# A change to a kernel

A Trainium2 kernel in Tile. Each change is traced through the code before it is run; then its result is given, and at the end why.

## The inputs

From the reference program:

~~~python
D_MODEL = 1024
BATCH = 1
SEQ = 128
DEPTH = 1
DEC_BATCH = 1
DEC_SEQ = 1024
PAST_LEN = 128
GRID_W = 64
HEAD_DIM = 64
ATTN_WIDTH = D_MODEL // 2
N_Q_HEADS = ATTN_WIDTH // HEAD_DIM
N_KV_HEADS = N_Q_HEADS // 4
KV_GROUP = N_Q_HEADS // N_KV_HEADS
AXIS_DIM = HEAD_DIM // 2
ROPE_THETA = 10000.0
ATTN_SCALE = HEAD_DIM ** -0.5
Q_BLOCK = 128
MLSTM_WIDTH = D_MODEL - ATTN_WIDTH
MLSTM_HEADS = 4
MLSTM_DK = MLSTM_WIDTH // MLSTM_HEADS
MLSTM_DV = MLSTM_DK
CHUNK = 128
D_FF = -(-8 * D_MODEL // (3 * 256)) * 256
EPS = 1e-6
F32 = jnp.float32
SPLIT_WIDTHS = [N_Q_HEADS * HEAD_DIM, N_KV_HEADS * HEAD_DIM, N_KV_HEADS * HEAD_DIM,
                MLSTM_WIDTH, MLSTM_WIDTH, MLSTM_WIDTH, MLSTM_WIDTH, 4 * MLSTM_HEADS]
N_IN = sum(SPLIT_WIDTHS)
SPLIT_POINTS = [int(v) for v in np.cumsum(SPLIT_WIDTHS)[:-1]]
kernel_name = 'hybrid_gqa_mlstm_diffusion_step'
_drawn_inputs = setup_inputs
def setup_inputs(seed: int = 0) -> dict:
    key = jax.random.key(seed)
    ks = jax.random.split(key, 24)
    nrm = lambda k, shape, s=1.0: jax.random.normal(k, shape, F32) * s
    base_gate = jnp.array([0.0, 1.0, 0.0, 1.0], F32)[:, None] * jnp.linspace(3.0, 6.0, MLSTM_HEADS, dtype=F32)[None, :]
    return {
        'x_prompt': nrm(ks[0], (BATCH, SEQ, D_MODEL)),
        'x_sample': nrm(ks[1], (DEC_BATCH, DEC_SEQ, D_MODEL)),
        'cache_k': nrm(ks[2], (DEC_BATCH, DEPTH, PAST_LEN, N_KV_HEADS, HEAD_DIM)),
        'cache_v': nrm(ks[3], (DEC_BATCH, DEPTH, PAST_LEN, N_KV_HEADS, HEAD_DIM)),
        'state_C': nrm(ks[4], (DEC_BATCH, DEPTH, 2, MLSTM_HEADS, MLSTM_DK, MLSTM_DV), 0.1),
        'state_n': nrm(ks[5], (DEC_BATCH, DEPTH, 2, MLSTM_HEADS, MLSTM_DK), 0.1),
        'state_m': nrm(ks[6], (DEC_BATCH, DEPTH, 2, MLSTM_HEADS), 0.5),
        'c': nrm(ks[7], (DEC_BATCH, D_MODEL)),
        'c_ctx': nrm(ks[8], (D_MODEL,)),
        'w_ada': nrm(ks[9], (DEPTH, D_MODEL, 6 * D_MODEL), 0.5 * D_MODEL ** -0.5),
        'b_ada': nrm(ks[10], (DEPTH, 6 * D_MODEL), 0.02),
        'norm1_w': 1.0 + nrm(ks[11], (DEPTH, D_MODEL), 0.05),
        'w_in': nrm(ks[12], (DEPTH, D_MODEL, N_IN), D_MODEL ** -0.5),
        'gate_bias': base_gate + nrm(ks[13], (DEPTH, 4, MLSTM_HEADS), 0.1),
        'q_norm_w': 1.0 + nrm(ks[14], (DEPTH, HEAD_DIM), 0.05),
        'k_norm_w': 1.0 + nrm(ks[15], (DEPTH, HEAD_DIM), 0.05),
        'mlstm_norm_w': 1.0 + nrm(ks[16], (DEPTH, MLSTM_WIDTH), 0.05),
        'w_out': nrm(ks[17], (DEPTH, D_MODEL, D_MODEL), D_MODEL ** -0.5),
        'norm2_w': 1.0 + nrm(ks[18], (DEPTH, D_MODEL), 0.05),
        'w_gu': nrm(ks[19], (DEPTH, D_MODEL, 2 * D_FF), D_MODEL ** -0.5),
        'w_down': nrm(ks[20], (DEPTH, D_FF, D_MODEL), D_FF ** -0.5),
        'final_norm_w': 1.0 + nrm(ks[21], (D_MODEL,), 0.05),
    }
def setup_inputs(seed=0):
    import zlib
    import numpy as np
    out = dict(_drawn_inputs(seed))
    spreads = {}
    factors = {'cache_k': 8.0,
     'cache_v': 8.0,
     'state_C': 8.0,
     'state_n': 8.0,
     'state_m': 8.0,
     'q_norm_w': 8.0,
     'mlstm_norm_w': 8.0,
     'norm2_w': 3.832}
    for name, (base, spread) in spreads.items():
        noise = np.random.default_rng([zlib.crc32(name.encode()), seed]).standard_normal(out[name].shape)
        drawn = base * np.exp(spread * noise) if base else spread * noise
        out[name] = __import__('jax').numpy.asarray(drawn.astype(out[name].dtype))
    for name, factor in factors.items():
        out[name] = (out[name] * factor).astype(out[name].dtype)
    return out
~~~

## The kernel

This version passes the check below. Parts that the changes do not touch are left out, as marked.

~~~python
import math
from contextlib import ExitStack
import concourse.bass as bass
import concourse.tile as tile
from concourse import mybir
from concourse._compat import with_exitstack
F32 = mybir.dt.float32
F32R = mybir.dt.float32r
F16 = mybir.dt.float16
BF16 = mybir.dt.bfloat16
I32 = mybir.dt.int32
AF = mybir.ActivationFunctionType
ALU = mybir.AluOpType
AX = mybir.AxisListType
PSUM = bass.MemoryType.PSUM
DRAM = bass.MemoryType.DRAM
P = 128
D = 1024
KD = D // P
NB = 9
NBL = 8
TOK = NB * P
NQ = 8
NKV = 2
HD = 64
NH = 4
N_IN = 2832
D_FF = 2816
NF = D_FF // P
EPS = 1e-6
CB = 3
NCH = NB // CB
CT = CB * P
GROUPS = [(0, 4), (4, 4), (8, 4), (12, 5), (17, 5)]
LAST = [(0, 5), (5, 5), (10, 4), (14, 4), (18, 4)]
PAIRS = [(0, 1), (2, 3), (4,), (5, 6), (7, 8)]
QFIRST = [(0, 1), (2,), (3,)]
QREST = [(4,), (5,), (6,), (7,), (8,)]
@with_exitstack
def hybrid_step(ctx: ExitStack, tc: tile.TileContext, I: dict, O: dict):
# ... lines 41 to 47 left out
    def nm(s):
        uid[0] += 1
        return f"{s}_{uid[0]}"
    def weave(main, side, n_main, n_side):
        due = 0.0
        for _ in main:
            due += n_side / n_main
            while due >= 1.0:
                next(side, None)
                due -= 1.0
    def emit(gen):
        for _ in gen:
            pass
    def chain(*gens):
        for g in gens:
            for v in g:
                yield v
    def xrow(b):
        if b == 0:
            return I["x_prompt"][0]
        return I["x_sample"][0, (b - 1) * P : b * P, :]
    def yrow(b):
        if b == 0:
            return O["y_prompt"][0]
        return O["y_sample"][0, (b - 1) * P : b * P, :]
# ... lines 73 to 77 left out
    cp = ctx.enter_context(tc.tile_pool(name="cp", bufs=1, reuse_waits="tile"))
    wp = ctx.enter_context(tc.tile_pool(name="wp", bufs=1, reuse_waits="tile"))
    drp = ctx.enter_context(tc.tile_pool(name="drp", bufs=1, space=DRAM, reuse_waits="tile"))
    es_b = ExitStack()
    psum = {"mm": es_b.enter_context(tc.tile_pool(name="pB", bufs=4, space=PSUM, reuse_waits="tile"))}
    def bank():
        return psum["mm"].tile([P, 512], F32, name=nm("mm"), tag="mm")
    q_d = [drp.tile([P, 512], F32, name=f"q_d{b}") for b in range(NB)]
    hm_d = drp.tile([TOK, 512], F32, name="hm_d")
    g_d = drp.tile([2, 2, D], F32, name="g_d")
    x1_d = [drp.tile([P, D], F32, name=f"x1_d{i}") for i in range(CB)]
    ident = cp.tile([P, P], F32, name="ident")
    dma(ident, I["k_ident"])
    def transpose(out, in_, n=P):
        nc.tensor.transpose(out, in_, ident[:n, :n])
    def bc(ap, axis, shape):
        return ap.unsqueeze(axis).to_broadcast(shape)
    def rsqrt(tp, ss, n, inv, cap=24):
        v = tp.tile([P, cap], F32, name=nm("rv"), tag="rv", bufs=2)[:, :n]
        y = tp.tile([P, cap], F32, name=nm("ry"), tag="ry", bufs=2)[:, :n]
        t = tp.tile([P, cap], F32, name=nm("rt"), tag="rt", bufs=2)[:, :n]
        h = tp.tile([P, cap], I32, name=nm("rh"), tag="rh", bufs=2)[:, :n]
        dve.tensor_scalar(out=v, in0=ss, scalar1=inv, scalar2=EPS, op0=ALU.mult, op1=ALU.add)
        dve.tensor_scalar(out=h, in0=v.bitcast(I32), scalar1=1, scalar2=None, op0=ALU.logical_shift_right)
        dve.tensor_scalar(out=y.bitcast(I32), in0=h, scalar1=-1, scalar2=0x5F3759DF, op0=ALU.mult, op1=ALU.add)
        for _ in range(3):
            dve.tensor_tensor(out=t, in0=y, in1=y, op=ALU.mult)
            dve.scalar_tensor_tensor(out=t, in0=t, scalar=-0.5, in1=v, op0=ALU.mult, op1=ALU.mult)
            dve.scalar_tensor_tensor(out=y, in0=t, scalar=1.5, in1=y, op0=ALU.add, op1=ALU.mult)
        return y
    def sub(out, full, hi, eng):
        (dve if eng == "dve" else pool).tensor_tensor(out=out, in0=full, in1=hi, op=ALU.subtract)
    lo_count = [0]
    def load_piece(srcs, shape, dve_every=3):
        a, b = shape
        n = a * b
        def view(t):
            return t[:, :n].rearrange("p (a b) -> p a b", b=b)
        raw = wp.tile([P, 1024], F32, name=nm("raw"), tag="raw", bufs=2)
        hi = wp.tile([P, 1024], F32R, name=nm("whi"), tag="whi", bufs=5)
        lo = wp.tile([P, 1024], F32R, name=nm("wlo"), tag="wlo", bufs=5)
# ... lines 119 to 125 left out
    scale1 = cp.tile([P, KD, 2], F32, name="scale1")
    shift1 = cp.tile([P, KD, 2], F32, name="shift1")
    scale2 = cp.tile([P, KD, 2], F32, name="scale2")
    shift2 = cp.tile([P, KD, 2], F32, name="shift2")
    sil = cp.tile([P, KD, 2], F32, name="sil")
    bcol = cp.tile([P, 48], F32, name="bcol")
    ncol = cp.tile([P, 16], F32, name="ncol")
    vsc = cp.tile([P, 4], F32, name="vsc")
    es_a = ExitStack()
    pA = es_a.enter_context(tc.tile_pool(name="pA", bufs=4, space=PSUM, reuse_waits="tile"))
    def bankA():
        return pA.tile([P, 512], F32, name=nm("wi"), tag="wi")
    es1 = ExitStack()
    gp = es1.enter_context(tc.tile_pool(name="gp", bufs=1, reuse_waits="tile"))
    QT = gp.tile([P, 4, P], F32, name="QT")
    NM3 = gp.tile([P, 2, P], BF16, name="NM3")
    decb = gp.tile([P, P], F32, name="decb")
    maskb = gp.tile([P, 2, P], BF16, name="maskb")
    identb = gp.tile([P, P], BF16, name="identb")
    selb = gp.tile([P, 36], BF16, name="selb")
    es0 = ExitStack()
    p0 = es0.enter_context(tc.tile_pool(name="p0", bufs=1, reuse_waits="tile"))
    es_w = ExitStack()
    awp = es_w.enter_context(tc.tile_pool(name="awp", bufs=1, side="right", reuse_waits="tile"))
    crow = p0.tile([16, P], F32, name="crow")
    nc.scalar.dma_start(crow[0:8, :], I["c_ctx"].rearrange("(k p) -> k p", p=P))
    nc.scalar.dma_start(crow[8:16, :], I["c"][0].rearrange("(k p) -> k p", p=P))
    brow = p0.tile([48, P], F32, name="brow")
    nc.scalar.dma_start(brow, I["b_ada"][0].rearrange("(k p) -> k p", p=P))
    nrow = p0.tile([16, P], F32, name="nrow")
# ... lines 156 to 158 left out
    for n in range(2):
        for k in range(KD):
            aw = awp.tile([P, D], F32, name=f"aw0_{n}_{k}")
# ... lines 162 to 164 left out
    for b in range(NB):
        x_t = p0.tile([P, D], F32, name=f"x{b}")
# ... lines 167 to 170 left out
    cT = p0.tile([P, 16], F32, name="cT")
# ... lines 172 to 177 left out
    thc = p0.tile([P, 16], F32, name="thc")
# ... lines 179 to 183 left out
    def cols_from_rows(out, n, j, r2):
        ps = bank()
        for k in range(4):
            transpose(ps[:, 2 * k : 2 * k + 2], r2[:, k * P : (k + 1) * P], 2)
        dve.tensor_tensor(out=out[:, 4 * j : 4 * j + 4, :], in0=ps[:, 0:8].rearrange("p (k c) -> p k c", c=2),
                          in1=bc(bcol[:, n * KD + 4 * j : n * KD + 4 * j + 4], 2, [P, 4, 2]), op=ALU.add)
    def finish_scale(out, w0):
        dve.tensor_scalar(out=out, in0=out, scalar1=1.0, scalar2=None, op0=ALU.add)
        dve.tensor_tensor(out=out, in0=out, in1=bc(ncol[:, w0 : w0 + KD], 2, [P, KD, 2]), op=ALU.mult)
    for n, out in ((0, shift1), (1, scale1)):
# ... lines 194 to 197 left out
        for j in range(2):
            r2 = p0.tile([2, 512], F32, name=nm("r20"), tag="r20", bufs=2)
# ... lines 200 to 203 left out
    hp = ctx.enter_context(tc.tile_pool(name="hp", bufs=1, side="right", reuse_waits="tile"))
    hTh = [hp.tile([P, KD, CT], F32R, name=f"hTh{c}", tag=f"b{2 * c}") for c in range(NCH)]
    hTl = [hp.tile([P, KD, CT], F32R, name=f"hTl{c}", tag=f"b{2 * c + 1}") for c in range(NCH)]
    es_h = ExitStack()
    kvp = es_h.enter_context(tc.tile_pool(name="kvp", bufs=1, side="right", reuse_waits="tile"))
    kall = kvp.tile([P, 10, NKV, HD], F32, name="kall")
    vall = kvp.tile([P, 10, NKV, HD], F32, name="vall")
    G = kvp.tile([P, 2, P], F32, name="G")
    gbias = kvp.tile([P, 16], F32, name="gbias")
    for c in range(NCH):
        ssx = p0.tile([P, CB], F32, name=f"ssx{c}")
        for i in range(CB):
            jk = p0.tile([P, D], BF16, name=nm("jk"), tag="jk", bufs=2)
            act(jk, xs[c * CB + i], AF.Square, accum_out=ssx[:, i : i + 1])
        rs = rsqrt(p0, ssx, CB, 1.0 / D)
        for i in range(CB):
# ... lines 220 to 222 left out
            for half in range(2):
# ... lines 224 to 227 left out
                full = p0.tile([P, 4, P], F32, name=nm("full"), tag="full", bufs=3)
# ... lines 229 to 241 left out
    ones2 = cp.tile([P, 2, 2], F32R, name="ones2")
    onesf = cp.tile([P, 2, 2], F32, name="onesf")
# ... lines 244 to 247 left out
    def ada_rest(adp):
        def a2(dt=F32):
            return adp.tile([P, 512], dt, name=nm("a2"), tag="a2", bufs=5)
        for n in (2, 3, 4, 5):
            for j in range(2):
                accs = [adp.tile([P, 512], F32, name=nm("acc"), tag=f"acc{c}", bufs=1) for c in range(2)]
# ... lines 254 to 280 left out
                else:
# ... lines 282 to 284 left out
                    if n == 5:
                        dve.tensor_scalar(out=r2, in0=r2, scalar1=0.5, scalar2=None, op0=ALU.mult)
                    dma(g_d[0 if n == 2 else 1, :, j * 512 : (j + 1) * 512], r2)
            if n == 4:
                finish_scale(scale2, KD)
            yield
    def linear_tok(pieces, c0, n, evac, groups=PAIRS, new=bankA):
        for grp in groups:
            banks = [new() for _ in grp]
            for k in range(KD):
                wh, wl = pieces[k // 2]
                for ps, b in zip(banks, grp):
                    c, i = divmod(b, CB)
                    sl = slice(i * P, (i + 1) * P)
                    ah, al = hTh[c][:, k, sl], hTl[c][:, k, sl]
# ... lines 300 to 311 left out
    for j in range(4):
        rows = w_in[2 * j * P : (2 * j + 2) * P, :].rearrange("(a p) n -> p a n", p=P)
        kvg.append(load_piece([
            (lambda v: v[:, :, 0:256], rows[:, :, 512:768]),
            (lambda v: v[:, :, 256:272], rows[:, :, 2816:2832]),
        ], (2, 272), 2))
    def evac_kvg(b, ps):
        bi = 9 if b == 0 else b - 1
        nc.scalar.copy(kall[:, bi], ps[:, 0:128].rearrange("p (h d) -> p h d", d=HD))
        nc.scalar.copy(vall[:, bi], ps[:, 128:256].rearrange("p (h d) -> p h d", d=HD))
        dve.tensor_tensor(
            out=Gv[:, :, :, 4 * b : 4 * b + 4],
            in0=ps[:, 256:272].rearrange("p (d t h) -> p d t h", d=2, t=2),
            in1=gbias.rearrange("p (d t h) -> p d t h", d=2, t=2), op=ALU.add)
    emit(linear_tok(kvg, 0, 272, evac_kvg))
    def gate_work(mlp):
        def g1(name, dt=F32, rows=P):
            return mlp.tile([P, P + 1], dt, name=name, tag="cs", bufs=18)[0:rows, 0:P]
        one = g1("one")
        dve.memset(one, 1.0)
        m0 = g1("m0", rows=1)
        dma(m0[:, 0:8], I["state_m"].rearrange("a b d h -> (a b) (d h)"))
        for d in range(2):
# ... lines 335 to 349 left out
        ga, gb_, gc, gd = g1("ga"), g1("gb"), g1("gc"), g1("gd")
        act(ga, fT, AF.Abs)
        act(ga, ga, AF.Exp, scale=-1.0)
        dve.tensor_scalar(out=gb_, in0=ga, scalar1=1.0, scalar2=None, op0=ALU.add)
        act(gc, gb_, AF.Ln)
        act(gd, gc, AF.Exp, scale=-1.0)
        dve.scalar_tensor_tensor(out=ga, in0=gb_, scalar=1.0, in1=ga, op0=ALU.subtract, op1=ALU.subtract)
        dve.tensor_tensor(out=ga, in0=ga, in1=gd, op=ALU.mult)
# ... lines 358 to 367 left out
        ends = g1("ends")[:, 0:2]
        for i, t in enumerate((bs, cm)):
            dve.tensor_copy(ends[0:64, i : i + 1], t[0:64, 127:128])
            dve.tensor_copy(ends[64:128, i : i + 1], t[64:128, 0:1])
# ... lines 372 to 375 left out
        transpose(ps[0:1, P : 2 * P], ends[:, 1:2])
        be, ae = g1("be", rows=1), g1("ae", rows=1)
        dve.tensor_copy(be, ps[0:1, 0:P])
        dve.tensor_copy(ae, ps[0:1, P : 2 * P])
        d0 = g1("d0", rows=1)
        Me = g1("Me", rows=1)
        Mp = g1("Mp", rows=1)
        sm = g1("sm", rows=1)
        for t in (d0, Me, Mp, sm):
            dve.memset(t, 0.0)
        def blk(t, d, lo, hi):
            return t[:, d * 64 + 4 * lo : d * 64 + 4 * hi]
        def blkh(t, d, h):
            v = t[:, d * 64 : d * 64 + 36].rearrange("p (b h) -> p b h", h=4)[:, 1:9, h]
            return v if d == 0 else v[:, ::-1]
        dve.tensor_copy(blk(d0, 0, 2, 9), blk(be, 0, 1, 8))
        dve.tensor_copy(blk(d0, 1, 1, 8), blk(be, 1, 2, 9))
# ... lines 393 to 402 left out
        for d in range(2):
            dma(O["new_state_m"][0, 0, d : d + 1, :], blk(sm, d, 0, 1))
        dec = g1("dec", rows=1)
        dve.tensor_tensor(out=dec, in0=Mp, in1=Me, op=ALU.subtract)
        act(dec, dec, AF.Exp)
        for _ in range(8):
            yield
# ... lines 410 to 419 left out
        NM = g1("NM")
        dve.tensor_scalar(out=NM, in0=cm, scalar1=-1.0, scalar2=None, op0=ALU.mult)
        qw_, qi_, qe_ = g1("qw_"), g1("qi_"), g1("qe_")
        act(qw_, ai, AF.Exp, bias=nMe)
        act(qi_, NM, AF.Exp, bias=mcol[:, 0:1])
        dve.tensor_tensor(out=qe_, in0=NM, in1=bs, op=ALU.subtract)
        act(qe_, qe_, AF.Exp)
        parts = [g1(f"nmp{i}", BF16) for i in range(3)]
        dve.tensor_copy(parts[0], NM)
# ... lines 429 to 436 left out
        ps = bank()
        for i, t in enumerate((ai, qw_, qi_, qe_)):
            transpose(ps[:, i * P : (i + 1) * P], t)
        dve.tensor_copy(QT, ps.rearrange("p (t x) -> p t x", t=4))
        yield
    def square_pieces(src):
        return [load_piece([(full_view, src[2 * j * P : (2 * j + 2) * P, :].rearrange("(a p) n -> p a n", p=P))], (2, 512))
                for j in range(4)]
    def norm_rope(qp, cc, ss, x, nb, nh, w, rb):
        skip = nb - (rb[1] - rb[0])
        n = nb * nh
        sq = qp.tile([P, 1024], F32, name=nm("nr0"), tag="nr0", bufs=1)[:, 0 : n * HD].rearrange("p (h d) -> p h d", d=HD)
        xf = x.rearrange("p b h d -> p (b h) d")
        act(sq, xf, AF.Square)
        ssum = qp.tile([P, 20], F32, name=nm("nrs"), tag="nrs", bufs=2)[:, :n]
        dve.tensor_reduce(out=ssum, in_=sq, axis=AX.X, op=ALU.add)
        r = rsqrt(qp, ssum, n, 1.0 / HD)
        pool.tensor_tensor(out=xf, in0=xf, in1=bc(r, 2, [P, n, HD]), op=ALU.mult)
        if skip:
# ... lines 456 to 458 left out
        t2 = qp.tile([P, 1024], F32, name=nm("nr1"), tag="nr0", bufs=1)[:, 0 : n * HD].rearrange("p (b h d) -> p b h d", b=nb, d=HD)
        for i, b in enumerate(range(rb[0], rb[1])):
            s4 = ss[:, b, :].rearrange("p (a f) -> p a f", a=2)
            x4 = x[:, skip + i].rearrange("p h (a f) -> p h a f", a=2)
            t4 = t2[:, skip + i].rearrange("p h (a f) -> p h a f", a=2)
            for f in range(2):
                dve.tensor_tensor(
# ... lines 466 to 470 left out
        pool.tensor_tensor(out=x[:, skip:], in0=x[:, skip:], in1=bc(cc[:, rb[0] : rb[1], :], 2, [P, m, nh, HD]), op=ALU.mult)
        dve.tensor_tensor(out=x[:, skip:], in0=x[:, skip:], in1=t2[:, skip:], op=ALU.add)
    def k_work(qp, cc, ss, kw):
        norm_rope(qp, cc, ss, kall[:, 9:10], 1, NKV, kw, (0, 0))
# ... lines 475 to 480 left out
        qone = qp.tile([1, P], F32, name="qone")
        dve.memset(qone, 1.0)
        vm = qp.tile([P, 4], F32, name="vm")
# ... lines 484 to 488 left out
        v1 = qp.tile([1, 4], F32, name="v1")
# ... lines 490 to 500 left out
    def evac_q(qp, cc, ss, qw):
        held = {}
        def evac(b, ps):
            grp = next(g for g in QFIRST + QREST if b in g)
            if b == grp[0]:
                held["t"] = qp.tile([P, 2, NQ, HD], F32, name=nm("qraw"), tag="qraw", bufs=2)
            qr = held["t"]
            nc.scalar.copy(qr[:, b - grp[0]], ps.rearrange("p (h d) -> p h d", d=HD))
            if b == grp[-1]:
                nb = len(grp)
                norm_rope(qp, cc, ss, qr[:, 0:nb], nb, NQ, qw, (max(grp[0], 1) - 1, grp[-1]))
                for i, bb in enumerate(grp):
                    dma(q_d[bb], qr[:, i].rearrange("p h d -> p (h d)"))
        return evac
    mlp = es1.enter_context(tc.tile_pool(name="mlp", bufs=1, reuse_waits="tile"))
    mwh = mlp.tile([P, 512], F32, name="mwh")
    dma(mwh, I["mlstm_norm_w"][0:1, :].to_broadcast([P, 512]))
    dve.tensor_scalar(out=mwh, in0=mwh, scalar1=0.5, scalar2=None, op0=ALU.mult)
    def qcol(i, d, b, h):
        c = d * 64 + b * 4 + h
        return QT[:, i, c : c + 1]
    MB = 9
    def head_pieces(h):
        pieces = []
        for j in range(4):
            rows = w_in[2 * j * P : (2 * j + 2) * P, 768:2816].rearrange("(a p) (t g n) -> p a t g n", p=P, t=4, g=NH)
            pieces.append(load_piece(
                [((lambda v, a=a: v[:, a, :].rearrange("p (t n) -> p t n", t=4)), rows[:, a, :, h, :]) for a in range(2)],
                (2, 512)))
        return pieces
    def head_project(h, st):
        pieces = head_pieces(h)
        st["q"] = [None] * NCH
        st["b"] = [None] * NB
        def evac(b, ps):
            kt = mlp.tile([P, P], F32, name=nm("kt"), tag="kt", bufs=MB)
            act(kt, ps[:, 0:P], AF.Copy, scale=P ** -0.5)
            va = mlp.tile([P, P + 1], F32, name=nm("va"), tag="va", bufs=MB)
            dve.tensor_copy(va[:, 0:P], ps[:, P : 2 * P])
            pool.memset(va[:, P : P + 1], 1.0)
            th = mlp.tile([P, P], F32, name=nm("th"), tag="th", bufs=2)
            act(th, ps[:, 2 * P : 3 * P], AF.Tanh, scale=0.5)
            so = mlp.tile([P, P], F32, name=nm("so"), tag="so", bufs=MB)
            dve.scalar_tensor_tensor(out=so, in0=th, scalar=1.0, in1=mwh[:, h * P : (h + 1) * P], op0=ALU.add, op1=ALU.mult)
            pt = bank()
            transpose(pt[:, 0:P], kt)
            kT = mlp.tile([P, P], F32, name=nm("kT"), tag="kT", bufs=MB)
            nc.scalar.copy(kT, pt[:, 0:P])
            st["b"][b] = (kT, kt, va, so)
        def q_group(cs):
# ... lines 551 to 558 left out
            for ps, c in zip(banks, cs):
                qT = mlp.tile([P, CT], F32, name=nm("qT"), tag="qTm", bufs=2 * NCH)
                dve.tensor_copy(qT, ps[:, 0:CT])
                st["q"][c] = qT
        yield from q_group((0, 1))
        yield from q_group((2,))
        yield from linear_tok(pieces, P, 3 * P, evac)
    def head_mlstm(h, st):
        blocks = st["b"]
        states = {}
        for d in range(2):
            order = list(range(1, NB)) if d == 0 else list(range(NBL, 0, -1))
            c0 = mlp.tile([P, P + 1], F32, name=nm("cs"), tag="cs", bufs=18)
            dma(c0[:, 0:P], I["state_C"][0, 0, d, h])
            dma(c0[:, P : P + 1], I["state_n"][0, 0, d, h].rearrange("(p o) -> p o", o=1))
            states[d, order[0]] = c0
            def weighted(b):
                wv = mlp.tile([P, P + 1], F32, name=nm("wv"), tag="wv", bufs=2)
                dve.tensor_scalar(out=wv, in0=blocks[b][2], scalar1=qcol(1, d, b, h), scalar2=None, op0=ALU.mult)
                return wv
# ... lines 579 to 581 left out
            for j, b in enumerate(seq):
# ... lines 583 to 585 left out
                if j + 2 < NBL:
                    ahead.append(weighted(seq[j + 2]))
                cn = mlp.tile([P, P + 1], F32, name=nm("cs"), tag="cs", bufs=18)
                if b == 0:
                    dve.tensor_copy(cn, pc[:, 0 : P + 1])
                    dma(O["new_state_C"][0, 0, d, h], cn[:, 0:P])
                    dma(O["new_state_n"][0, 0, d, h].rearrange("(p o) -> p o", o=1), cn[:, P : P + 1])
                else:
                    col = d * 64 + b * 4 + h
                    dve.scalar_tensor_tensor(out=cn, in0=states[d, b], scalar=decb[:, col : col + 1], in1=pc[:, 0 : P + 1],
# ... lines 596 to 598 left out
        hm = mlp.tile([P, NB, P], F32, name=nm("hm"), tag="hm", bufs=1)
        ssh = mlp.tile([P, NB], F32, name=nm("ssh"), tag="ssh", bufs=1)
        def weights(b):
            qTb = st["q"][b // CB][:, b % CB * P : (b % CB + 1) * P]
            pd = bank()
            mm(pd[:, 0:P], blocks[b][0], qTb, start=True, stop=True)
# ... lines 605 to 607 left out
            dt = mlp.tile([P, 2, P], F32, name=nm("dt"), tag="dt", bufs=2)
            for d in range(2):
                act(dt[:, d], pd[:, (d + 1) * P : (d + 2) * P], AF.Exp, bias=qcol(0, d, b, h))
            sd = mlp.tile([P, 2, P], F32, name=nm("sd"), tag="sd", bufs=2)
            dve.tensor_tensor(out=sd, in0=bc(pd[:, 0:P], 1, [P, 2, P]), in1=dt, op=ALU.mult)
# ... lines 613 to 615 left out
        for b in range(NB):
            qTb, sd = ahead.pop(0)
            _, _, va, so = blocks[b]
            nu = mlp.tile([P, 2, P + 1], F32, name=nm("nu"), tag="nu", bufs=2)
            if b + 1 < NB:
                ahead.append(weights(b + 1))
            yield
            if b > 0:
# ... lines 624 to 626 left out
                it = mlp.tile([P, 2, P + 1], F32, name=nm("it"), tag="it", bufs=1)
                for d in range(2):
                    act(it[:, d], pm[:, d * 256 : d * 256 + P + 1], AF.Copy, scale=qcol(2, d, b, h))
            yield
            pn = bank()
# ... lines 632 to 634 left out
            if b > 0:
                dve.tensor_tensor(out=nu, in0=pnv, in1=it, op=ALU.add)
            else:
                dve.tensor_copy(nu, pnv)
            dn = mlp.tile([P, 2], F32, name=nm("dn"), tag="dn", bufs=3)
# ... lines 640 to 647 left out
            jk = mlp.tile([P, P], BF16, name=nm("jkh"), tag="jkh", bufs=1)
            act(jk, hm[:, b, :], AF.Square, accum_out=ssh[:, b : b + 1])
            pool.tensor_tensor(out=hm[:, b, :], in0=hm[:, b, :], in1=so, op=ALU.mult)
            yield
        r = rsqrt(mlp, ssh, NB, 1.0 / P)
        pool.tensor_tensor(out=hm, in0=hm, in1=bc(r, 2, [P, NB, P]), op=ALU.mult)
        dma(hm_d[:, h * P : (h + 1) * P].rearrange("(b p) n -> p b n", p=P), hm)
        yield
    def beside(*sides):
        due = [0.0] * len(sides)
        while True:
            for i, (g, rate) in enumerate(sides):
                due[i] += rate
                while due[i] >= 1.0:
                    next(g, None)
                    due[i] -= 1.0
            yield
    es_r = ExitStack()
    ada = ada_rest(es_r.enter_context(tc.tile_pool(name="adp", bufs=1, side="right", reuse_waits="tile")))
    sts = [{} for _ in range(NH)]
    gates = gate_work(mlp)
    weave(head_project(0, sts[0]), beside((gates, 0.55), (ada, 0.4)), 56, 56)
    emit(gates)
    scan = head_mlstm(0, sts[0])
    weave(head_project(1, sts[1]), beside((scan, 1.1), (ada, 0.4)), 56, 56)
    emit(scan)
    scan = head_mlstm(1, sts[1])
    weave(head_project(2, sts[2]), beside((scan, 1.1), (ada, 0.55)), 56, 56)
    emit(scan)
    emit(ada)
    es_r.close()
    es_r = ExitStack()
    qp = es_r.enter_context(tc.tile_pool(name="qp", bufs=1, side="right", reuse_waits="tile"))
    qw = qp.tile([P, HD], F32, name="qw")
    kw = qp.tile([P, HD], F32, name="kw")
# ... lines 683 to 685 left out
    def tables(w):
        cc = qp.tile([P, NBL, HD], F32, name=nm("cc"), tag="cc")
        ss = qp.tile([P, NBL, HD], F32, name=nm("ss"), tag="ss")
        dma(cc, I["k_cos"].rearrange("(b p) d -> p b d", p=P))
        dma(ss, I["k_sin"].rearrange("(b p) d -> p b d", p=P))
        pool.tensor_tensor(out=cc, in0=cc, in1=bc(w, 1, [P, NBL, HD]), op=ALU.mult)
        s5 = ss.rearrange("p b (a g f) -> p b a g f", a=2, g=2)
        w4 = w.rearrange("p (a g f) -> p a g f", a=2, g=2)
        for g in range(2):
            pool.tensor_tensor(out=s5[:, :, :, g], in0=s5[:, :, :, g], in1=bc(w4[:, :, 1 - g], 1, [P, NBL, 2, 16]), op=ALU.mult)
        return cc, ss
    cc, ss = tables(kw)
    kwork = k_work(qp, cc, ss, kw)
    scan = head_mlstm(2, sts[2])
    weave(head_project(3, sts[3]), beside((scan, 1.1), (kwork, 0.3)), 56, 56)
    emit(scan)
    emit(kwork)
    scan = head_mlstm(3, sts[3])
    cc, ss = tables(qw)
    w_q = square_pieces(w_in[:, 0:512])
    ev_q = evac_q(qp, cc, ss, qw)
    weave(linear_tok(w_q, 0, 512, ev_q, QFIRST), scan, 24, 66)
    emit(scan)
    es1.close()
    es_a.close()
    es_b.close()
    big = [hp.tile([P, KD * CT], F32R, name=f"kst{kv}", tag=f"b{kv}") for kv in range(NKV)]
    kst = [t[:, 0 : 2 * (NB + 1) * P].rearrange("p (t n) -> p t n", t=2) for t in big]
    mix_spare = [t[:, 2 * (NB + 1) * P :].rearrange("p (k x) -> p k x", k=4) for t in big]
    def key_stacks():
        for grp in ((0, 1, 2, 3), (4, 5, 6, 7), (8, 9)):
            cs = slice(grp[0] * P, (grp[-1] + 1) * P)
            n = len(grp) * P
            ps = bank()
            for j, i in enumerate(grp):
                transpose(ps[:, j * P : (j + 1) * P], kall[:, i].rearrange("p h d -> p (h d)"))
            for kv in range(NKV):
# ... lines 723 to 731 left out
    ap = ctx.enter_context(tc.tile_pool(name="ap", bufs=1, reuse_waits="tile"))
    ap2 = ctx.enter_context(tc.tile_pool(name="ap2", bufs=1, reuse_waits="tile"))
    es_b = ExitStack()
    psum["mm"] = es_b.enter_context(tc.tile_pool(name="pB0", bufs=2, space=PSUM, reuse_waits="tile"))
    psum["S"] = es_b.enter_context(tc.tile_pool(name="pS0", bufs=2, space=PSUM, reuse_waits="tile"))
    psum["po"] = None
    vs = ap.tile([P, 10, NKV, 2, HD], F16, name="vs")
# ... lines 739 to 743 left out
    def attention(c, oT, done):
        late = []
        for i in range(CB):
            b = c * CB + i
            nk = 1 if b == 0 else NB
            qr = ap.tile([P, NQ, HD], F32, name=nm("qr"), tag="qr", bufs=1)
            nc.scalar.dma_start(qr.rearrange("p h d -> p (h d)"), q_d[b])
            qT = ap.tile([P, NQ, P], F32R, name=nm("qT"), tag="qT", bufs=1)
# ... lines 752 to 763 left out
            for h in range(NQ):
                kv = h // 4
                if h % 2 == 0:
                    phT = ap2.tile([P, 2, NB, P], F16, name=nm("phT"), tag="phT", bufs=2)
                    plT = ap2.tile([P, 2, NB, P], F16, name=nm("plT"), tag="plT", bufs=2)
                pr = ap2.tile([P, 3, CT], F32, name=nm("pr"), tag="pr", bufs=2)
                ph = ap2.tile([P, 3, CT], F16, name=nm("ph"), tag="ph", bufs=2)
                pl = ap2.tile([P, 3, CT], F16, name=nm("pl"), tag="pl", bufs=2)
                st = ap.tile([P, 4], F32, name=nm("st"), tag="st", bufs=4)
                if b == 0:
                    prv, phv, plv = pr[:, 0:1, 0:P], ph[:, 0:1, 0:P], pl[:, 0:1, 0:P]
                    parts, w, c0 = 1, P, NB * P
                else:
                    prv, phv, plv = pr, ph, pl
                    parts, w, c0 = 3, CT, 0
                S = psum["S"].tile([P, 3, 512], F32, name=nm("S"), tag="S")
# ... lines 780 to 783 left out
                dve.tensor_reduce(out=st[:, 0:1], in_=Sv, axis=AX.XY, op=ALU.max, negate=True)
                act(prv, Sv, AF.Exp, bias=st[:, 0:1], accum_out=st[:, 1:2])
                dve.reciprocal(st[:, 2:3], st[:, 1:2])
                dve.tensor_scalar(out=st[:, 3:4], in0=st[:, 2:3], scalar1=2.0 ** 14, scalar2=None, op0=ALU.mult)
                act(prv, prv, AF.Copy, scale=st[:, 3:4])
                dve.tensor_copy(phv, prv)
                sub(plv, prv, phv, "pool")
# ... lines 791 to 793 left out
                yield
                if late and h % 2 == 1:
                    late.pop()()
                    yield
                if h % 2 == 1:
                    def values(phT=phT, plT=plT, kv=kv, nk=nk, b=b, i=i, j=h // 2):
                        po = psum["po"].tile([P, 512], F32, name=nm("po"), tag="po") if psum["po"] else bank()
                        for n in range(nk):
                            vi = 9 if b == 0 else n
                            v = vs[:, vi, kv].rearrange("p t d -> p (t d)")
                            mm(po[:, 0:256], v, phT[:, :, n, :], start=(n == 0), stop=False)
                            mm(po[:, 0:256], v, plT[:, :, n, :], start=False, stop=(n == nk - 1))
                        ol = ap2.tile([64, 256], F32, name=nm("ol"), tag="ol", bufs=1)
                        act(ol, po[64:128, 0:256], AF.Copy, scale=vsc[64:128, 1:2])
                        for g in range(2):
                            dve.scalar_tensor_tensor(out=oT[64 * g : 64 * g + 64, j, i * P : (i + 1) * P],
                                                     in0=po[0:64, g * P : (g + 1) * P], scalar=vsc[0:64, 1:2],
                                                     in1=ol[:, g * P : (g + 1) * P], op0=ALU.mult, op1=ALU.add)
                        if j == 3:
                            done.add(i)
                    late.append(values)
        late.pop()()
        yield
    def new_oT():
        return ap2.tile([P, 4, CT], F32, name=nm("oT"), tag="oT", bufs=1)
    oT = new_oT()
    done = set()
    att = attention(0, oT, done)
    weave(linear_tok(w_q, 0, 512, ev_q, QREST, bank), chain(key_stacks(), att), 40, 11)
    es_r.close()
    es_h.close()
    ft = ctx.enter_context(tc.tile_pool(name="ft", bufs=1, side="right", reuse_waits="tile"))
    fp = ctx.enter_context(tc.tile_pool(name="fp", bufs=1, side="right", reuse_waits="tile"))
    def a_tiles():
        return (hp.tile([P, KD, CT], F32R, name=nm("aTh"), tag="b2"),
                hp.tile([P, KD, CT], F32R, name=nm("aTl"), tag="b3"))
    def new_x1(c):
        x1 = hp.tile([P, CB, D], F32, name=nm("x1"), tag=f"b{4 + c % 2}")
        for i in range(CB):
            dma(x1[:, i, :], xrow(c * CB + i) if c < 2 else x1_d[i])
        return [x1[:, i, :] for i in range(CB)]
    def gate_bc(idx, c, n):
        cs = slice(n * 512, (n + 1) * 512)
        gl = ft.tile([P, 512], F32, name=nm("gl"), tag="gl", bufs=1)
        dma(gl, g_d[idx, 1:2, cs].to_broadcast([P, 512]))
        if c > 0:
            return lambda b: gl
        gx = ft.tile([P, 512], F32, name=nm("gx"), tag="gx", bufs=1)
        dma(gx, g_d[idx, 0:1, cs].to_broadcast([P, 512]))
        return lambda b: gx if b == 0 else gl
    def t2():
        return ft.tile([P, 512], F32, name=nm("t2"), tag="t2", bufs=3)
    def add_gated(x1, ps, g, n):
        cs = slice(n * 512, (n + 1) * 512)
        t = t2()
        dve.tensor_tensor(out=t, in0=ps, in1=g, op=ALU.mult)
        dve.tensor_tensor(out=x1[:, cs], in0=x1[:, cs], in1=t, op=ALU.add)
    def three_blocks(lhs, pieces, nk, done):
        for grp in ((0,), (1, 2)):
# ... lines 853 to 864 left out
    def out_pieces(half):
        ws = []
        for n in range(2):
            pieces = []
            for j in range(2):
                r0 = half * 512 + 2 * j * P
                rows = w_out[r0 : r0 + 2 * P, n * 512 : (n + 1) * 512].rearrange("(a p) n -> p a n", p=P)
                pieces.append(load_piece([(full_view, rows)], (2, 512)))
            ws.append(pieces)
        return ws
    def out_gates():
        gs = []
        for n in range(2):
            gl = ft.tile([P, 512], F32, name=nm("gl"), tag=("gl", "gx")[n], bufs=1)
            dma(gl, g_d[0, 1:2, n * 512 : (n + 1) * 512].to_broadcast([P, 512]))
            gs.append(gl)
        return gs
    def out_block(ws, n, th, tl):
        ps = bank()
        for k in range(4):
            wh, wl = ws[n][k // 2]
            mm(ps, th[:, k], wh[:, k % 2, :], start=(k == 0), stop=False)
            mm(ps, th[:, k], wl[:, k % 2, :], start=False, stop=False)
            mm(ps, tl[:, k], wh[:, k % 2, :], start=False, stop=(k == 3))
        return ps
    def prefill(x1s, gs, gx):
        ath, atl = a_tiles()
        ws = out_pieces(1)
        def load_hm(b):
            if b == NB:
                return None
            hm = t2()
            dma(hm, hm_d[b * P : (b + 1) * P, :])
            return hm
        ahead = load_hm(0)
        for b in range(NB):
            c, i = divmod(b, CB)
            s = b % 6
            th, tl = (t[:, s // 3 * 4 : s // 3 * 4 + 4, s % 3 * P : (s % 3 + 1) * P] for t in (ath, atl))
# ... lines 904 to 911 left out
            for n in range(2):
                cs = slice(n * 512, (n + 1) * 512)
                ps = out_block(ws, n, th, tl)
                g = gx[n] if b == 0 else gs[n]
                if c < 2:
                    add_gated(x1s[c][i], ps, g, n)
                else:
                    xt = t2()
                    dma(xt, xrow(b)[:, cs])
                    t = t2()
                    dve.tensor_tensor(out=t, in0=ps, in1=g, op=ALU.mult)
                    dve.tensor_tensor(out=xt, in0=xt, in1=t, op=ALU.add)
                    dma(x1_d[i][:, cs], xt)
                yield
    def attn_out(c, a, oT, gs, gx=None, ready=None, then=None):
        ws = None
        x1 = a["x1"]
        a["rs"] = []
        for i in range(CB):
            while ready is not None and i not in ready:
                yield False
            b = c * CB + i
            if gx is None and i != 1:
                t = ap.tile([P, NQ, P], F32R, name=nm("mx"), tag="qT", bufs=1)
                th, tl = t[:, 0:4], t[:, 4:8]
            else:
                th, tl = mix_spare
            o = oT[:, :, i * P : (i + 1) * P]
            nc.scalar.copy(th, o)
            sub(tl, o, th.bitcast(F32), "dve")
            yield True
            ws = ws or out_pieces(0)
            for n in range(2):
                ps = out_block(ws, n, th, tl)
                add_gated(x1[i], ps, gx[n] if b == 0 else gs[n], n)
                yield True
            a["rs"].append(stats(x1, i))
            if then is not None and i > 0:
                yield from then(i - 1)
        if then is not None:
            yield from then(CB - 1)
    def stats(x1, i):
        s1 = fp.tile([P, 1], F32, name=nm("s1"), tag="s1", bufs=3)
        jk = ft.tile([P, D], BF16, name=nm("jk"), tag="t2", bufs=3)
        act(jk, x1[i], AF.Square, accum_out=s1)
        return rsqrt(fp, s1, 1, 1.0 / D, 1)
    def norm2(c, a, i):
        x1 = a["x1"][i]
        if "h2" not in a:
            a["h2"] = a_tiles()
        th, tl = a["h2"]
        r = a["rs"][i]
        cnd = 0 if c * CB + i == 0 else 1
        for half in range(2):
            y = t2() if half else fp.tile([P, 512], F32, name=nm("y"), tag="y", bufs=1)
            act(y, x1[:, half * 512 : (half + 1) * 512], AF.Copy, scale=r)
            ps = bank()
            for j in range(4):
                transpose(ps[:, j * P : (j + 1) * P], y[:, j * P : (j + 1) * P])
            full = fp.tile([P, 4, P], F32, name=nm("fl"), tag="fl", bufs=1)
            for j in range(4):
                k = half * 4 + j
                dve.tensor_scalar(
                    out=full[:, j, :], in0=ps[:, j * P : (j + 1) * P],
                    scalar1=scale2[:, k, cnd : cnd + 1], scalar2=shift2[:, k, cnd : cnd + 1],
                    op0=ALU.mult, op1=ALU.add)
            oh = th[:, half * 4 : half * 4 + 4, i * P : (i + 1) * P]
            nc.scalar.copy(oh, full)
            sub(tl[:, half * 4 : half * 4 + 4, i * P : (i + 1) * P], full, oh.bitcast(F32), "dve")
            yield True
    def gate_up(a, f0, nf):
        th, tl = a["h2"]
        acts = a["act"] = []
        for f in range(f0, f0 + nf):
            pg, pu = bank(), bank()
            for off, ps in ((0, pg), (D_FF, pu)):
                src = w_gu[:, off + f * P : off + (f + 1) * P].rearrange("(k p) n -> p k n", p=P)
                wh, wl = load_piece([(full_view, src)], (KD, P))
                for k in range(KD):
                    mm(ps[:, 0:CT], wh[:, k, :], th[:, k, :], start=(k == 0), stop=False)
                    mm(ps[:, 0:CT], wh[:, k, :], tl[:, k, :], start=False, stop=False)
                    mm(ps[:, 0:CT], wl[:, k, :], th[:, k, :], start=False, stop=(k == KD - 1))
                yield
            tn = fp.tile([P, CT], F32, name=nm("tn"), tag="tn", bufs=2)
            act(tn, pg[:, 0:CT], AF.Tanh, scale=0.5)
            dve.scalar_tensor_tensor(out=tn, in0=tn, scalar=1.0, in1=pu[:, 0:CT], op0=ALU.add, op1=ALU.mult)
            dve.tensor_tensor(out=tn, in0=tn, in1=pg[:, 0:CT], op=ALU.mult)
            hl = fp.tile([P, 2, CT], F32R, name=nm("hl"), tag="hl", bufs=5)
            ah, al = hl[:, 0], hl[:, 1]
            nc.scalar.copy(ah, tn)
            sub(al, tn, ah.bitcast(F32), "pool")
            acts.append((ah, al))
    def down(c, a, f0, nf, n):
        g = gate_bc(1, c, n)
        acts = a["act"]
        pieces = []
        for j in range(0, nf, 2):
            m = min(2, nf - j)
            rows = w_down[(f0 + j) * P : (f0 + j + m) * P, n * 512 : (n + 1) * 512].rearrange("(a p) n -> p a n", p=P)
            pieces.append(load_piece([(full_view, rows)], (m, 512)))
        yield from three_blocks(
            lambda k, i: (acts[k][0][:, i * P : (i + 1) * P], acts[k][1][:, i * P : (i + 1) * P]),
            pieces, nf, lambda i, ps: add_gated(a["x1"][i], ps, g(c * CB + i), n))
    def finish(c, a):
        x1 = a["x1"]
        fw = []
        for n in range(2):
            fw.append(ft.tile([P, 512], F32, name=nm("fw"), tag=("gl", "gx")[n], bufs=1))
            dma(fw[n], I["final_norm_w"][n * 512 : (n + 1) * 512].rearrange("(o n) -> o n", o=1).to_broadcast([P, 512]))
        for i in range(CB):
            r = stats(x1, i)
            for n in range(2):
                v = x1[i][:, n * 512 : (n + 1) * 512]
                dve.scalar_tensor_tensor(out=v, in0=v, scalar=r, in1=fw[n], op0=ALU.mult, op1=ALU.mult)
            dma(yrow(c * CB + i), x1[i])
            yield
    def down_last(c, a, f0, nf):
        gs, ws = [], []
        for n in range(2):
            pieces = []
            for j in range(0, nf, 2):
                rows = w_down[(f0 + j) * P : (f0 + j + 2) * P, n * 512 : (n + 1) * 512].rearrange("(a p) n -> p a n", p=P)
                pieces.append(load_piece([(full_view, rows)], (2, 512)))
            ws.append(pieces)
            gl = ft.tile([P, 512], F32, name=nm("gl"), tag=("gl", "gx")[n], bufs=1)
            dma(gl, g_d[1, 1:2, n * 512 : (n + 1) * 512].to_broadcast([P, 512]))
            gs.append(gl)
        for i in range(CB):
            sl = slice(i * P, (i + 1) * P)
            for n in range(2):
                ps = bank()
                for k in range(nf):
                    wh, wl = ws[n][k // 2]
                    ah, al = a["act"][k][0][:, sl], a["act"][k][1][:, sl]
                    mm(ps, ah, wh[:, k % 2, :], start=(k == 0), stop=False)
                    mm(ps, ah, wl[:, k % 2, :], start=False, stop=False)
                    mm(ps, al, wh[:, k % 2, :], start=False, stop=(k == nf - 1))
                cs = slice(n * 512, (n + 1) * 512)
                t = t2()
                dve.tensor_tensor(out=t, in0=ps, in1=gs[n], op=ALU.mult)
                dve.tensor_tensor(out=a["x1"][i][:, cs], in0=a["x1"][i][:, cs], in1=t, op=ALU.add)
            yield
    cur, nxt = {}, {}
    cur["x1"], nxt["x1"] = new_x1(0), new_x1(1)
    gs = out_gates()
    gx = []
    gx_all = wp.tile([P, D], F32, name="gx_all", tag="raw", bufs=2)
    dma(gx_all, g_d[0, 0:1, :].to_broadcast([P, D]))
    for n in range(2):
        gx.append(gx_all[:, n * 512 : (n + 1) * 512])
    oT0 = oT
    side = chain(prefill((cur["x1"], nxt["x1"]), gs, gx),
                 attn_out(0, cur, oT0, gs, gx, done, lambda i: norm2(0, cur, i)))
    for k, _ in enumerate(att):
        for _ in range(1):
            if next(side, None) is False:
                break
    es_b.close()
    for name, bufs in (("mm", 4), ("po", 1), ("S", 1)):
        psum[name] = ctx.enter_context(tc.tile_pool(name="p3" + name, bufs=bufs, space=PSUM, reuse_waits="tile"))
    while len(cur.get("rs", ())) < CB:
        next(side)
    oT = new_oT()
    att = attention(1, oT, set())
    for _ in side:
        next(att)
    def groups(c, a, lst):
        for f0, nf in lst:
            yield from gate_up(a, f0, nf)
            yield from down(c, a, f0, nf, 0)
            yield from down(c, a, f0, nf, 1)
    def previous(c, a):
        if c > 0:
            emit(finish(c - 1, a["prev"]))
            yield
        if c == 1:
            a["next"]["x1"] = new_x1(2)
            yield
    cur["next"] = nxt
    for c in range(NCH):
        if c + 1 < NCH:
            main = groups(c, cur, GROUPS[:-1])
            for _ in range(4):
                next(main)
            weave(main, chain(previous(c, cur), att), 62, 44)
            emit(att)
            emit(attn_out(c + 1, nxt, oT, out_gates()))
            f0, nf = GROUPS[-1]
            emit(gate_up(cur, f0, nf))
            n2 = chain(*[norm2(c + 1, nxt, i) for i in range(CB)])
            weave(chain(down(c, cur, f0, nf, 0), down(c, cur, f0, nf, 1)), n2, 8, 6)
            emit(n2)
            if c + 2 < NCH:
                oT = new_oT()
                att = attention(c + 2, oT, set())
            nxt["prev"] = cur
            cur = nxt
            nxt = cur["next"] = {}
        else:
            main = groups(c, cur, LAST[:-1])
            for _ in range(4):
                next(main)
            weave(main, previous(c, cur), 8, 3)
            emit(main)
            emit(gate_up(cur, *LAST[-1]))
            fin = finish(c, cur)
            for _ in down_last(c, cur, *LAST[-1]):
                next(fin, None)
TC_OPTS = dict(schedule_with_timeline_sim=True)
_INS = ["x_prompt", "x_sample", "cache_k", "cache_v", "state_C", "state_n", "state_m", "c", "c_ctx",
        "w_ada", "b_ada", "norm1_w", "w_in", "gate_bias", "q_norm_w", "k_norm_w", "mlstm_norm_w",
        "w_out", "norm2_w", "w_gu", "w_down", "final_norm_w"]
_OUTS = [("y_prompt", (1, 128, 1024)), ("y_sample", (1, 1024, 1024)), ("new_cache_k", (1, 1, 128, 2, 64)),
         ("new_cache_v", (1, 1, 128, 2, 64)), ("new_state_C", (1, 1, 2, 4, 128, 128)),
         ("new_state_n", (1, 1, 2, 4, 128)), ("new_state_m", (1, 1, 2, 4))]
def _constants():
# ... lines 1128 to 1136 left out
    for ids in (t // grid, t % grid):
        ang = ids.astype(f)[:, None] * inv
        cos.append(np.concatenate([np.cos(ang), np.cos(ang)], 1))
        sin.append(np.concatenate([-np.sin(ang), np.sin(ang)], 1))
    sel = np.zeros((P, 36), f)
    sel[np.arange(108), np.arange(108) % 36] = 1.0
    return {"k_sel": sel, "k_ident": np.eye(P, dtype=f), "k_mask": mask.astype(f),
            "k_cos": np.concatenate(cos, 1).astype(f), "k_sin": np.concatenate(sin, 1).astype(f)}
def kernel(**inputs):
    import numpy as _np
    import concourse.bacc as _bacc
    from concourse.bass_utils import run_bass_kernel_spmd as _run
    nc = _bacc.Bacc("TRN2", target_bir_lowering=False, num_devices=1)
    arrays, ins, outs = {}, {}, {}
    host = {n: inputs[n] for n in _INS}
    host.update(_constants())
    for name, a in host.items():
        a = _np.ascontiguousarray(a)
        arrays[f"in_{name}_dram"] = a
        ins[name] = nc.dram_tensor(f"in_{name}_dram", a.shape, mybir.dt.from_np(a.dtype), kind="ExternalInput").ap()
    for name, shape in _OUTS:
        outs[name] = nc.dram_tensor(f"out_{name}_dram", shape, F32, kind="ExternalOutput").ap()
# ... lines 1159 to 1163 left out
~~~

## The check

Each version is built for the chip and then run in the instruction-level simulator with its race detector on. The run must end, and the outputs must be finite and agree with the reference within bounds. A version can fail by a data race, a semaphore race, a deadlock, NaN or inf, wrong values, a read of memory that it has not written, or a refusal by the build. The simulator fills memory that was never written with NaN and refuses most reads of bytes that still belong to an earlier tile. Tile gives a tile its slot at its first write; tiles of one tag take their slots in the order in which the code first writes them, while other ready work may be reordered; a deadlock over slots is found when the kernel is built. The race detector takes semaphore waits and drains, with what follows from them, as order. Queue order serves between TensorE's matmuls and transposes, except in the row-tile case below; on another engine it does not order a compute instruction's write after an earlier compute instruction's read, whatever the distance. It also counts as data races, when nothing orders them, two engines on one PSUM bank and 32-partition quadrant, reads included; two matmuls from different row tiles of one tiling mode into one bank and quadrant; and two Pool instructions in which different Q7 cores both read or both write the same 16 partitions, the cores being counted from each operand's start partition. A wait on an engine's compute instruction covers its earlier compute instructions. Most reads of SBUF or PSUM bytes last written under another tensor's name are refused, padding included.

## Change 1, to the kernel above

~~~diff
--- before.py
+++ after.py
@@ -945,16 +945,21 @@
                 ps = out_block(ws, n, th, tl)
                 add_gated(x1[i], ps, gx[n] if b == 0 else gs[n], n)
                 yield True
-            a["rs"].append(stats(x1, i))
+            if then is not None:
+                a["rs"].append(stats(x1[i : i + 1])[0])
+        if then is None:
+            a["rs"] = stats(x1)
             if then is not None and i > 0:
                 yield from then(i - 1)
         if then is not None:
             yield from then(CB - 1)
-    def stats(x1, i):
-        s1 = fp.tile([P, 1], F32, name=nm("s1"), tag="s1", bufs=3)
-        jk = ft.tile([P, D], BF16, name=nm("jk"), tag="t2", bufs=3)
-        act(jk, x1[i], AF.Square, accum_out=s1)
-        return rsqrt(fp, s1, 1, 1.0 / D, 1)
+    def stats(rows):
+        s1 = fp.tile([P, CB], F32, name=nm("s1"), tag="s1", bufs=3)
+        for i, x in enumerate(rows):
+            jk = ft.tile([P, D], BF16, name=nm("jk"), tag="t2", bufs=3)
+            act(jk, x, AF.Square, accum_out=s1[:, i : i + 1])
+        r = rsqrt(fp, s1[:, 0 : len(rows)], len(rows), 1.0 / D, CB)
+        return [r[:, i : i + 1] for i in range(len(rows))]
     def norm2(c, a, i):
         x1 = a["x1"][i]
         if "h2" not in a:
@@ -1018,8 +1023,9 @@
         for n in range(2):
             fw.append(ft.tile([P, 512], F32, name=nm("fw"), tag=("gl", "gx")[n], bufs=1))
             dma(fw[n], I["final_norm_w"][n * 512 : (n + 1) * 512].rearrange("(o n) -> o n", o=1).to_broadcast([P, 512]))
+        rs = stats(x1) if c + 1 < NCH else None
         for i in range(CB):
-            r = stats(x1, i)
+            r = rs[i] if rs else stats(x1[i : i + 1])[0]
             for n in range(2):
                 v = x1[i][:, n * 512 : (n + 1) * 512]
                 dve.scalar_tensor_tensor(out=v, in0=v, scalar=r, in1=fw[n], op0=ALU.mult, op1=ALU.mult)
@@ -1090,12 +1096,13 @@
     cur["next"] = nxt
     for c in range(NCH):
         if c + 1 < NCH:
-            main = groups(c, cur, GROUPS[:-1])
+            main = groups(c, cur, GROUPS[:3])
             for _ in range(4):
                 next(main)
-            weave(main, chain(previous(c, cur), att), 62, 44)
+            weave(main, chain(previous(c, cur), att), 44, 44)
             emit(att)
             emit(attn_out(c + 1, nxt, oT, out_gates()))
+            emit(groups(c, cur, GROUPS[3:-1]))
             f0, nf = GROUPS[-1]
             emit(gate_up(cur, f0, nf))
             n2 = chain(*[norm2(c + 1, nxt, i) for i in range(CB)])
~~~

### Trace

1. The diff, hunk by hunk.
 - Hunk 1a, `attn_out`: the per-row `a["rs"].append(...)` moves under `if then is not None:`. A new `if then is None:` after the loop sets `a["rs"] = stats(x1)`. The unchanged lines `if then is not None and i > 0: yield from then(i - 1)` now sit below that new `if`.
 - Hunk 1b, `stats(rows)`: `s1` becomes [P, 3] (tag "s1"), `jk` keeps tag "t2", one `rsqrt` of cap 3 (fp tags "rv", "ry", "rt", "rh"), and it returns a list of [P, 1] columns.
 - Hunk 2, `finish`: one `stats(x1)` for chunks 0 and 1, and a per-row call for chunk 2.
 - Hunk 3, main loop: `GROUPS[:3]` is woven with attention, the weave count becomes 44, and `groups(c, cur, GROUPS[3:-1])` is emitted after `attn_out`.

2. `stats` itself. For three rows, `act(jk, x, AF.Square, accum_out=s1[:, i : i + 1])` writes columns 0, 1 and 2, and `rsqrt` reads `s1[:, 0:3]`, all written. For one row (`x1[i : i + 1]` is a Python list slice of length 1) only column 0 is written and `s1[:, 0:1]` is read. Inside `rsqrt`, `cap=CB` with `[:, :n]` limits each operation to the n columns, so columns 1 and 2 of a one-row tile stay unread. The [P, 1] column serves as `scale=r` in `norm2` and `scalar=r` in `finish`; both are fp32 per-partition pointer operands, which the Trainium skill allows on ScalarE and VectorE. `jk` is [P, 1024] bf16, 2048 bytes, the same size as a `t2` tile. Growth is 8 bytes of data in each small tile. This hunk holds.

3. `attn_out` with `then` None (the calls in the main loop for chunks 1 and 2). Loop trips i = 0, 1, 2 write `th`, `tl`, two `out_block` results and two `add_gated` calls each, and append nothing. After the loop `a["rs"] = stats(x1)` is a list of three columns of one "ry" tile. The inner test `if then is not None and i > 0` is evaluated with `then` None, so it is false. Then `n2` reads `a["rs"][0..2]`. One "ry" slot is held instead of three tiles over two slots, so slot pressure drops.

4. `attn_out` with `then` set: the first call, `attn_out(0, cur, oT0, gs, gx, done, lambda i: norm2(0, cur, i))`. Question: which `norm2` calls still happen?
 - i = 0: two gated adds, then `a["rs"].append(...)`; length 1. Nothing else stands in the loop body.
 - i = 1: the same; length 2. Before the change `then(0)` ran here.
 - i = 2: the same; length 3. Before the change `then(1)` ran here.
 - After the loop: `if then is None:` is false, so the whole block is skipped, the `yield from then(i - 1)` inside it included. That line is unreachable for any `then`, as its guard contradicts the enclosing one.
 - Last: `yield from then(CB - 1)` runs `then(2)`, i.e. `norm2(0, cur, 2)`.
 So `norm2(0, cur, 0)` and `norm2(0, cur, 1)` are never issued from here.

5. Question: does another line run them for chunk 0? The only other use of `norm2` is `n2 = chain(*[norm2(c + 1, nxt, i) for i in range(CB)])`, which covers chunks 1 and 2. For c = 0, `cur` goes straight to `main = groups(c, cur, GROUPS[:3])`. No printed line fills blocks 0 and 1 of chunk 0.

6. What `gate_up` reads for chunk 0. `norm2(0, cur, 2)` finds no "h2" key and sets `a["h2"] = a_tiles()`, two [P, 8, 384] F32R tiles on tags "b2" and "b3". It writes `th[:, half * 4 : half * 4 + 4, i * P : (i + 1) * P]` with i = 2: columns 256 to 383 of every k, in both halves, and the same of `tl`. Columns 0 to 255 of each k have no writer. Then `gate_up(a, f0, nf)` with f = 0, k = 0 runs `mm(ps[:, 0:CT], wh[:, k, :], th[:, k, :], ...)`: the moving operand is `th[:, 0, :]`, all 384 columns, two thirds of them unwritten under this tile's name.

7. What those bytes hold. Tags "b2" and "b3" in `hp` have `bufs=1`, so the new tiles take the slots that `prefill` used: `ath, atl = a_tiles()`. Its blocks use `s = b % 6`, giving `t[:, s // 3 * 4 : ..., s % 3 * P : ...]`, so the nine blocks address all four-k halves and all three column ranges. The bytes of columns 0 to 255 therefore last belonged to `ath` and `atl`, another tile name (and, before that, `hTh1` and `hTl1`). The checker refuses such a read. Nothing reaches PSUM as a plausible number first, since the refusal is at the read.

8. Does anything stop the run or the build sooner? The drive of `side`: `while len(cur.get("rs", ())) < CB: next(side)` ends when the third append lands, which step 4 gives. Then `for _ in side: next(att)` takes the two yields of `norm2(0, cur, 2)`, and `att` for chunk 1 has at least 24 yields, one per head and block, so no StopIteration. Slots: the three one-row `stats` tiles of chunk 0 cycle through "ry" with two buffers; r0 and r1 have no reader beyond `rsqrt`, so their slots free at once. The tile r2 is read by `norm2` directly after. No cycle appears in the printed lines.

9. `finish` for c < 2: `rs = stats(x1)` reads the three rows before the in-place scale `out=v, in0=v`; each row's Square precedes that row's overwrite in the code, so Tile orders the write after the read across ScalarE and VectorE. `rs[i]` values sit in one "ry" tile that later rows still read, with no further `rsqrt` in that loop. For c = 2 it is the former per-row form. It closes there.

10. Main-loop reordering. `GROUPS[3:-1]` is `[(12, 5)]`, so the groups together are still 0–3, 4–7, 8–11, 12–16, 17–21, all 22. With nf = 5 the five "hl" buffers suffice, and `a["act"]` is rebuilt by each `gate_up`. `out_gates` and `gate_bc` share "gl" and "gx", and the `attn_out` reads come earlier in the code than the next `gate_bc` writes. `attn_out` for c + 1 touches `nxt["x1"]`, which `previous` has filled: chunk 1 by `new_x1(1)` at the start, chunk 2 by `new_x1(2)` in `previous(1)`. The weave rate only changes issue positions, and `emit(att)` finishes attention. `load_piece` is partly left out and is not changed.

11. Weighing. The `stats`, `finish` and weave changes hold on the printed lines. The indentation of `yield from then(i - 1)` removes two of the three second-norm blocks for chunk 0, on every schedule, and the first `gate_up` matmul of chunk 0 then reads columns 0–255 of the "h2" tiles, which no line wrote and which hold `prefill`'s tile. The forecast is a refusal of that read. Wrong values would be the symptom only without that refusal.

Verdict before the run: it reads memory that it has not written, or goes out of bounds (chance of passing: 2 in 100).

### Result

The version read memory that it had not written, or went out of bounds.

~~~text
RuntimeError: Attempt to read data for sbuf tensor aTh_1565_6877 (id: 1280) accessed memory that's potentially conflicting with
  - aTh_1315_5678 (line 828, id: 1093)
~~~

## Trying a fix

Steps 4 to 7 found this: aTh_1565_6877 (id 1280) is chunk 0's "h2" high tile, and aTh_1315_5678 (line 828, id 1093) is the one from `prefill`. The repair must restore `then(0)` and `then(1)` inside the row loop, after each append; the batched `stats(x1)` stays.

~~~diff
--- before.py
+++ after.py
@@ -948,8 +948,8 @@
             if then is not None:
                 a["rs"].append(stats(x1[i : i + 1])[0])
+                if i > 0:
+                    yield from then(i - 1)
         if then is None:
             a["rs"] = stats(x1)
-            if then is not None and i > 0:
-                yield from then(i - 1)
         if then is not None:
             yield from then(CB - 1)
~~~

Rows 0 and 1 are normalised again, so all 384 columns of both tiles are written before `gate_up`. With two "ry" slots, the third per-row result follows `then(0)`, the last reader of the first, as in the kernel before the change. The remaining risk is in the new order of groups and attention; yields for three groups likely come to 48, less four, which matches 44. A second fault looks unlikely. Chance of passing: 92 in 100.

The patched version passed the check.

The pass confirms that blocks 0 and 1 now have their writer; the patched version was not run on a chip. The patch cures the fault and gives up no part of the change. "after each append" is false: `if i > 0:` runs `then` after the second and third only. The count of 48 yields guessed at the left-out lines of `three_blocks`. No run tested the regrouping alone.

## Why change 1 failed

The deciding rule, that most reads of an earlier tile's bytes under a new name are refused, comes from the check. Before the change the guarded `yield from` stood in the row loop and wrote blocks 0 and 1 before `gate_up`; the last `yield from` wrote block 2, as it still does. By the code, a chip would be harmed too (not run): blocks 0 and 1 of chunk 0 would multiply leftover `prefill` operands instead of normalised rows.

The trace in hindsight. Steps 4 to 7 decided it, and they hold.

Step 8 is false where it says "takes the two yields of `norm2(0, cur, 2)`". In the failing version, the `next(side)` that makes the third append runs straight on to the first yield inside `norm2`, since nothing yields between; one yield is left for `for _ in side: next(att)`. The conclusion there, that `att` does not run out, is unaffected.

The patched version keeps the batched `stats`, the `finish` change and the `GROUPS[3:-1]` order, so its pass bears out steps 2, 3, 9 and 10 in so far as these parts cause no failure together; it does not measure the slot pressure of step 3. Step 10 is loose where it says that `previous` has filled `nxt["x1"]`: that holds for chunk 2 only, and the tile of chunk 1 comes from `cur["x1"], nxt["x1"] = new_x1(0), new_x1(1)` before the loop. Its conclusion is unaffected.

To carry over. When a diff inserts a new `if` above unchanged lines, reread those lines at their new nesting and check whether their guard can still hold; then list which slices of a shared tile lose their writer.
